# Load buffers turned into a six-slot rotating pool, with new column splits, new engine orders and a fold of the last row group on the scalar engine

A Trainium2 kernel in Tile, reviewed for correctness before it was run.

## The reference

~~~python
import numpy as np
def setup_inputs():
    batch, dim = 1024, 4096
    p = np.random.rand(batch, dim).astype(np.float32) + 1e-8
    p = p / np.sum(p, axis=-1, keepdims=True)
    q = np.random.rand(batch, dim).astype(np.float32) + 1e-8
    q = q / np.sum(q, axis=-1, keepdims=True)
    return {"p": p, "q": q}
def reference(p: np.ndarray, q: np.ndarray) -> np.ndarray:
    m = 0.5 * (p + q)
    kl_pm = np.sum(p * np.log(p / (m + 1e-8) + 1e-8), axis=-1)
    kl_qm = np.sum(q * np.log(q / (m + 1e-8) + 1e-8), axis=-1)
    return (0.5 * (kl_pm + kl_qm)).astype(np.float32)
import numpy as _np_drawn
_drawn = setup_inputs
def setup_inputs():
    _np_drawn.random.seed(12609776)
    return _drawn()
~~~

## The kernel before

This version passed the check below.

~~~python
from contextlib import ExitStack
import concourse.bass as bass
import concourse.tile as tile
from concourse import bass_utils, mybir
from concourse.masks import make_identity
from concourse._compat import with_exitstack
SHIFT = 6634.0
TINY = 1e-30
MMN = 512
SW = (1536, 1536)
AW = 256
AB_BUFS = 5
C_BUFS = 4
LOADS = [
    [512, 256, 832, 960, 768, 768],
    [512, 896, 832, 768, 1088],
    [1280, 1408, 1408],
    [1152, 1408, 1536],
    [1280, 1536, 1280],
    [1408, 1408, 1280],
    [256, 1536, 1536, 768],
    [2048, 2048],
]
LOGS = [
    [512, 256, 832, 960, 768, 768],
    [512, 896, 832, 768, 1088],
    [1280, 1408, 1408],
    [1152, 1408, 1536],
    [1280, 1536, 1280],
    [1408, 1408, 1280],
    [256, 1536, 1536, 768],
    [768, 1024, 896, 512, 512, 384],
]
PRODUCTS = [
    [512, 256, 832, 1728, 768],
    [512, 896, 832, 1856],
    [1280, 1408, 1408],
    [1152, 1408, 1536],
    [1280, 1536, 1280],
    [1408, 1408, 1280],
    [1792, 1536, 768],
    [768, 1024, 896, 512, 512, 384],
]
SUMS = [
    [512, 256, 448, 384, 384, 384, 960, 768],
    [512, 896, 832, 768, 1088],
    [1280, 1408, 1408],
    [1152, 1408, 1536],
    [1280, 1536, 1280],
    [1408, 1408, 1280],
    [256, 1536, 1280, 1024],
    [1536, 1408, 1152],
]
HW = 2
SPLIT = 5
APART = 6
FUSED_M = 1
FUSED_S = 4
ACT_ORDER = """
p0 q0 c0 p1 q1 c1 p2 q2 c2 c3 p3 q3 c4 c5 p4 q4 c6 q5 c7 q6 c8 q7 c9 q8 c10 q9 c11 q10 c12
q11 c13 q12 c14 q13 c15 q14 c16 q15 c17 q16 c18 c19 q17 q18 c20 c21 q19 c22 q20 c23 q21
c24 c25 q22 c26 q23 q24 c27 q25 c28 q26 c29 q27 q28 c30 q29 c31 q30 q31 q32 A7
"""
PE_ORDER = """
W22 F2 F3 X0 X1 F4 F5 X2 X3 F6 X4 X5 F7 F8 X6 F9 X7 F10 X8 F11 X9 F12 X10 X11 F13 W8 X12
F14 F15 X13 F16 X14 F17 X15 F18 X16 F19 X17 F20 X18 F21 X19 F22 X20 F23 X21 F24 F25 X22
F26 S25 X23 F27 F28 S26 X24 M21 F29 S27 M22 M23 F30 F31 M24 M25 W10 M26 W4 M27 M28
"""
DVE_ORDER = """
a0 a1 u0 x0 u1 x1 u2 u3 x2 x3 u4 u5 x4 x5 u6 x6 u7 x7 u8 x8 f0 u9 x9 u10 x10 u11 x11 u12
x12 u13 f1 x13 u14 x14 u15 x15 u16 x16 f2 u17 x17 u18 x18 u19 x19 f3 u20 x20 u21 x21 u22
f4 x22 u23 s25 x23 u24 s26 x24 m21 s27 f5 m22 s28 m23 s29 m24 f6 m25 s30 m26 s31 m27 m28
m29 f7
"""
@with_exitstack
def kernel_body(
    ctx: ExitStack,
    tc: tile.TileContext,
    p: bass.AP,
    q: bass.AP,
    out: bass.AP,
):
    nc = tc.nc
    P = nc.NUM_PARTITIONS
    Alu = mybir.AluOpType
    Act = mybir.ActivationFunctionType
    AX = mybir.AxisListType.X
    n_rows, n_cols = p.shape
    assert q.shape == (n_rows, n_cols)
    assert n_rows % P == 0
    n_rg = n_rows // P
    assert n_cols == 4096 and n_rg == 8
    fp32 = mybir.dt.float32
    fp16 = mybir.dt.float16
    pv = p.rearrange("(p g) d -> g p d", g=n_rg)
    qv = q.rearrange("(p g) d -> g p d", g=n_rg)
    ov = out.rearrange("(p g) -> p g", g=n_rg)
    def ranges(widths):
        r = []
        for g in range(n_rg):
            col = 0
            for w in widths[g]:
                r.append((g, col, w))
                col += w
            assert col == n_cols
        return r
    loads, logs, prods, parts = ranges(LOADS), ranges(LOGS), ranges(PRODUCTS), ranges(SUMS)
    assert loads[:HW] == logs[:HW] == prods[:HW] == parts[:HW]
    split = loads[HW][1]
    NL, NM, NS = len(logs), len(prods), len(parts)
    def overlap(a, b):
        return a[0] == b[0] and a[1] < b[1] + b[2] and b[1] < a[1] + a[2]
    def apart(r):
        return r[0] >= APART
    small = ctx.enter_context(tc.tile_pool(name="small", bufs=1))
    lnp = ctx.enter_context(tc.tile_pool(name="lnp", bufs=AB_BUFS))
    mid = ctx.enter_context(tc.tile_pool(name="mid", bufs=C_BUFS))
    psp = [
        ctx.enter_context(tc.tile_pool(name=f"psp{k}", bufs=1, space=bass.MemoryType.PSUM))
        for k in range(2)
    ]
    psa = ctx.enter_context(tc.tile_pool(name="psa", bufs=2, space=bass.MemoryType.PSUM))
    ctx.enter_context(tc.manual_schedule())
    early = []
    for i in range(HW):
        t32 = small.tile([P, 2, loads[i][2]], fp32, tag=f"pq32_{i}")
        early.append(t32)
    data = []
    for g in range(n_rg):
        t16 = small.tile([P, 2, n_cols - (split if g == 0 else 0)], fp16, tag=f"pq{g}")
        data.append(t16)
    def pq(g, c0, w):
        if g == 0:
            for i in range(HW):
                if loads[i] == (g, c0, w):
                    return early[i]
            c0 -= split
            assert c0 >= 0
        return data[g][:, :, c0 : c0 + w]
    for i in range(HW):
        g, c0, w = loads[i]
        nc.sync.dma_start(out=early[i][:, 0, :], in_=pv[g, :, c0 : c0 + w])
        nc.scalar.dma_start(out=early[i][:, 1, :], in_=qv[g, :, c0 : c0 + w])
    warm = small.tile([P, 1], fp32, tag="warm")
    nc.vector.memset(warm, 1.0)
    nc.scalar.activation(out=warm, in_=warm, func=Act.Ln)
    def cast_loads(some):
        for g, c0, w in some:
            v = pq(g, c0, w)
            nc.gpsimd.dma_start(out=v[:, 0, :], in_=pv[g, :, c0 : c0 + w])
            nc.gpsimd.dma_start(out=v[:, 1, :], in_=qv[g, :, c0 : c0 + w])
    cast_loads(loads[HW : HW + 1])
    ident = small.tile([P, P], fp16, tag="ident")
    make_identity(nc, ident)
    ones = small.tile([P, AW], fp16, tag="ones")
    nc.vector.memset(ones, 1.0)
    zero = small.tile([P, P], fp16, tag="zero")
    nc.vector.memset(zero, 0.0)
    cast_loads(loads[HW + 1 :])
    half = small.tile([P, P], fp16, tag="half")
    nc.vector.tensor_scalar(
        out=half, in0=ident, scalar1=0.5, scalar2=0.0, op0=Alu.mult, op1=Alu.add
    )
    less = small.tile([P, P], fp16, tag="less")
    nc.vector.tensor_scalar(
        out=less, in0=ident, scalar1=-0.5, scalar2=0.0, op0=Alu.mult, op1=Alu.add
    )
    res = small.tile([P, n_rg], fp32, tag="res")
    run = small.tile([P, NS + NM + n_rg], fp32, tag="run")
    def order(text):
        return [(w[0], int(w[1:])) for w in text.split()]
    pe_order, act_order, dve_order = order(PE_ORDER), order(ACT_ORDER), order(DVE_ORDER)
    def fused(kind, i):
        return i >= NM - FUSED_M if kind == "m" else kind == "s" and i >= NS - FUSED_S
    def range_of(kind, i):
        return prods[i] if kind in "mM" else parts[i]
    adds = {g: [o for o in pe_order if o[0] in "XMS" and range_of(*o)[0] == g] for g in range(n_rg)}
    act_folds = ("A", n_rg - 1) in act_order
    chain = {}
    for g in range(n_rg):
        own = [o for o in dve_order if o == ("f", g) or (fused(*o) and range_of(*o)[0] == g)]
        if g < n_rg - 1 or act_folds:
            own = [o for o in own if o[0] != "f"] + [("f", g)]
        chain[g] = own
    ab, c, s, product, acc = {}, {}, {}, {}, {}
    state = {"used": 0, "last": {}, "sums": [], "open": set()}
    def next_run(o, g):
        before = state["last"].get(g, 0.0)
        if o == chain[g][-1]:
            return before, res[:, g : g + 1]
        k = state["used"]
        state["used"] += 1
        state["last"][g] = run[:, k : k + 1]
        return before, run[:, k : k + 1]
    def accumulator(g):
        if g not in acc:
            acc_t = psa.tile([P, MMN], fp32, tag="acc")
            acc[g] = acc_t
    def op_a(j):
        s32 = small.tile([P, parts[j][2]], fp32, tag=f"s32_{j}")
        nc.vector.tensor_tensor(
            out=s32, in0=early[j][:, 0, :], in1=early[j][:, 1, :], op=Alu.add
        )
        s[j] = s32
    def idle_matmuls(n):
        if not state["sums"]:
            g, weights, alone = 0, ident, True
        else:
            g, weights, alone = state["sums"][-1], zero, False
            assert g in state["open"], "no sum is open here"
        for _ in range(n):
            nc.tensor.matmul(
                out=acc[g][:, :AW], lhsT=weights, rhs=ones, start=alone, stop=alone
            )
    def op_F(j):
        g, c0, w = parts[j]
        k = (j - HW) % 2
        st = psp[k].tile([P, SW[k]], fp32, tag=f"s{k}")
        v = pq(g, c0, w)
        for b in range(0, w, MMN):
            m = min(MMN, w - b)
            for t in range(2):
                nc.tensor.matmul(
                    out=st[:, b : b + m],
                    lhsT=ident,
                    rhs=v[:, t, b : b + m],
                    start=t == 0,
                    stop=t == 1,
                )
        s[j] = st[:, :w]
    def logs_of_loads(i, which):
        g, c0, w = logs[i]
        (k,) = [k for k in range(NM) if overlap(prods[k], logs[i])]
        if k not in ab:
            ab_t = lnp.tile([P, 2, prods[k][2]], fp16, tag="ab")
            ab[k] = ab_t
        o = c0 - prods[k][1]
        nc.scalar.activation(
            out=ab[k][:, which, o : o + w],
            in_=pq(g, c0, w)[:, which, :],
            func=Act.Ln,
            bias=TINY,
            scale=SHIFT,
        )
    def op_p(i):
        assert i < SPLIT
        logs_of_loads(i, 0)
    def op_q(i):
        logs_of_loads(i, 1 if i < SPLIT else slice(0, 2))
    def op_c(j):
        w = parts[j][2]
        c_t = mid.tile([P, max(SW)], fp16, tag="c")
        nc.scalar.activation(
            out=c_t[:, :w], in_=s[j], func=Act.Ln, bias=SHIFT * 1e-8, scale=SHIFT * 0.5
        )
        c[j] = c_t[:, :w]
    def logs_of(j):
        (k,) = [k for k in range(NM) if overlap(prods[k], parts[j])]
        o = parts[j][1] - prods[k][1]
        return ab[k][:, :, o : o + parts[j][2]]
    def op_u(j):
        v = logs_of(j)
        nc.vector.tensor_tensor(
            out=v,
            in0=v,
            in1=c[j].unsqueeze(1).to_broadcast([P, 2, parts[j][2]]),
            op=Alu.subtract,
        )
    def op_x(j):
        v, u = logs_of(j), pq(*parts[j])
        into = v if j < HW else u
        nc.vector.tensor_tensor(out=into, in0=u, in1=v, op=Alu.mult)
        product["X", j] = into
    def op_m(k):
        g, c0, w = prods[k]
        u = pq(g, c0, w)
        if not fused("m", k):
            nc.vector.tensor_tensor(out=ab[k], in0=u, in1=ab[k], op=Alu.mult)
            product["M", k] = ab[k]
            return
        before, now = next_run(("m", k), g)
        nc.vector.tensor_tensor_reduce(
            out=ab[k], in0=u, in1=ab[k], scale=0.5, scalar=before,
            op0=Alu.mult, op1=Alu.add, accum_out=now,
        )
    def op_s(j):
        if not fused("s", j):
            nc.vector.tensor_tensor(out=c[j], in0=s[j], in1=c[j], op=Alu.mult)
            product["S", j] = c[j].unsqueeze(1)
            return
        before, now = next_run(("s", j), parts[j][0])
        nc.vector.tensor_tensor_reduce(
            out=c[j], in0=s[j], in1=c[j], scale=-0.5, scalar=before,
            op0=Alu.mult, op1=Alu.add, accum_out=now,
        )
    def add_up(kind, i):
        g, _, w = range_of(kind, i)
        accumulator(g)
        if (kind, i) == adds[g][0]:
            state["sums"].append(g)
            state["open"].add(g)
        if (kind, i) == adds[g][-1]:
            state["open"].discard(g)
        v = product[kind, i]
        todo = [(t, b) for t in range(v.shape[1]) for b in range(0, w, AW)]
        for n, (t, b) in enumerate(todo):
            m = min(AW, w - b)
            nc.tensor.matmul(
                out=acc[g][:, :m],
                lhsT=less if kind == "S" else half,
                rhs=v[:, t, b : b + m],
                start=(kind, i) == adds[g][0] and n == 0,
                stop=(kind, i) == adds[g][-1] and n == len(todo) - 1,
            )
    def op_A(g):
        folded = small.tile([P, 1], fp32, tag="folded")
        unused = small.tile([P, AW], fp16, tag="unused")
        nc.scalar.activation(out=unused, in_=acc[g][:, :AW], func=Act.Copy, accum_out=folded)
        state["folded"] = folded
    def op_f(g):
        if act_folds and g == n_rg - 1:
            nc.vector.tensor_tensor(
                out=res[:, g : g + 1], in0=state["folded"], in1=state["last"][g], op=Alu.add
            )
            return
        before, now = next_run(("f", g), g)
        if len(chain[g]) == 1:
            nc.vector.tensor_reduce(out=now, in_=acc[g][:, :AW], axis=AX, op=Alu.add)
            return
        junk = small.tile([P, AW], fp16, tag="junk")
        nc.vector.tensor_tensor_reduce(
            out=junk, in0=acc[g][:, :AW], in1=ones, scale=1.0, scalar=before,
            op0=Alu.mult, op1=Alu.add, accum_out=now,
        )
    def c_free(j):
        if not apart(parts[j]):
            return ("u", j)
        return ("s", j) if fused("s", j) else ("S", j)
    def ab_free(k):
        if apart(prods[k]):
            return [("m", k) if fused("m", k) else ("M", k)]
        return [("x", j) for j in range(NS) if overlap(prods[k], parts[j])]
    def product_of(i):
        (k,) = [k for k in range(NM) if overlap(prods[k], logs[i])]
        return k
    def after(kind, i):
        if kind == "F" and i - 2 >= HW:
            return [("s" if apart(parts[i - 2]) else "c", i - 2)]
        if kind == "q" and i < SPLIT:
            return [("p", i)]
        if kind in "pq" and product_of(i) >= AB_BUFS:
            return ab_free(product_of(i) - AB_BUFS)
        if kind == "c":
            return [("a" if i < HW else "F", i)] + ([c_free(i - C_BUFS)] if i >= C_BUFS else [])
        if kind == "x":
            return [("u", i)]
        if kind == "u":
            return [("c", i)] + [("q", k) for k in range(NL) if overlap(logs[k], parts[i])]
        if kind == "m":
            return [("q", k) for k in range(NL) if overlap(logs[k], prods[i])]
        if kind == "s":
            return [("c", i)]
        if kind in "XMS":
            g = range_of(kind, i)[0]
            return [(kind.lower(), i)] + ([("f", g - 2)] if g >= 2 else [])
        if kind == "W":
            return []
        if kind == "f":
            if act_folds and i == n_rg - 1:
                return chain[i][:-1] + [("A", i)]
            return chain[i][: chain[i].index(("f", i))] + adds[i]
        if kind == "A":
            return adds[i]
        return []
    accumulator(0)
    ops = dict(a=op_a, F=op_F, p=op_p, q=op_q, c=op_c, u=op_u, x=op_x, m=op_m, s=op_s, f=op_f, A=op_A)
    queues = [list(pe_order), list(act_order), list(dve_order)]
    emitted = set()
    while any(queues):
        moved = False
        for todo in queues:
            while todo and all(d in emitted for d in after(*todo[0])):
                kind, i = todo.pop(0)
                if kind == "W":
                    idle_matmuls(i)
                    moved = True
                    continue
                if kind in "XMS":
                    add_up(kind, i)
                else:
                    ops[kind](i)
                emitted.add((kind, i))
                moved = True
        assert moved, [todo[:1] for todo in queues]
    want = {("q", i) for i in range(NL)} | {("c", j) for j in range(NS)}
    want |= {("a" if j < HW else "F", j) for j in range(NS)}
    want |= {("s" if apart(parts[j]) else "x", j) for j in range(NS)}
    want |= {("u", j) for j in range(NS) if not apart(parts[j])}
    want |= {("m", k) for k in range(NM) if apart(prods[k])}
    want |= {(k.upper(), i) for k, i in want if k in "xms" and not fused(k, i)}
    want |= {("f", g) for g in range(n_rg)} | {("p", i) for i in range(SPLIT)}
    if act_folds:
        want.add(("A", n_rg - 1))
    assert emitted == want
    pe_order = [o for o in pe_order if o[0] != "W"]
    assert len(pe_order) + len(act_order) + len(dve_order) == len(want)
    nc.sync.dma_start(out=ov, in_=res)
_INS = ['p', 'q']
_OUTS = [((1024,), 'float32')]
def kernel(**inputs):
    import numpy as _np
    import concourse.bacc as _bacc
    import concourse.tile as _tile
    from concourse import mybir as _mybir
    from concourse.bass_utils import run_bass_kernel_spmd as _run
    nc = _bacc.Bacc("TRN2", target_bir_lowering=False, num_devices=1)
    arrays, args = {}, []
    for name in _INS:
        a = _np.ascontiguousarray(inputs[name])
        if a.dtype.kind in "iu":
            a = a.astype(_np.int64)
        arrays[f"in_{name}_dram"] = a
        args.append(nc.dram_tensor(f"in_{name}_dram", a.shape, _mybir.dt.from_np(a.dtype), kind="ExternalInput").ap())
    for i, (shape, dtype) in enumerate(_OUTS):
        dt = _mybir.dt.from_np(_np.dtype(dtype))
        args.append(nc.dram_tensor(f"out_{i}_dram", shape, dt, kind="ExternalOutput").ap())
    with _tile.TileContext(nc) as tc:
        kernel_body(tc, *args)
    r = _run(nc, [arrays], core_ids=[0])
    got = tuple(r.results[0][f"out_{i}_dram"] for i in range(len(_OUTS)))
    return got[0]
~~~

## The change

The kernel computes the Jensen-Shannon divergence of 1024 row pairs in eight row groups, with hand-written orders for the tensor, scalar and vector engines. This version replaces eight resident fp16 input tiles by a pool of six full-width tiles, and issues the loads of groups 6 and 7 once the sums of groups 0 and 1 have been issued. The freed space goes to wider log products and a fifth `c` buffer, and the column splits and orders are retuned. The last group's fold becomes one Identity activation whose bias is the running vector-engine sum, pre-scaled by 1/256, so its accumulator writes the final column directly.

~~~diff
--- before.py
+++ after.py
@@ -9,69 +9,69 @@
 MMN = 512
 SW = (1536, 1536)
 AW = 256
 AB_BUFS = 5
-C_BUFS = 4
+C_BUFS = 5
+DATA_BUFS = 6
 LOADS = [
-    [512, 256, 832, 960, 768, 768],
-    [512, 896, 832, 768, 1088],
-    [1280, 1408, 1408],
+    [576, 384, 864, 1088, 1184],
+    [1280, 1536, 1280],
     [1152, 1408, 1536],
-    [1280, 1536, 1280],
-    [1408, 1408, 1280],
-    [256, 1536, 1536, 768],
+    [1024, 1024, 1024, 1024],
+    [1024, 1024, 1024, 1024],
+    [2048, 640, 128, 768, 512],
+    [1280, 1280, 1536],
     [2048, 2048],
 ]
 LOGS = [
-    [512, 256, 832, 960, 768, 768],
-    [512, 896, 832, 768, 1088],
-    [1280, 1408, 1408],
+    [576, 384, 864, 1088, 1184],
+    [1280, 1536, 1280],
     [1152, 1408, 1536],
-    [1280, 1536, 1280],
+    [2048, 2048],
+    [2048, 2048],
     [1408, 1408, 1280],
-    [256, 1536, 1536, 768],
-    [768, 1024, 896, 512, 512, 384],
+    [1280, 1280, 1536],
+    [1152, 1024, 768, 512, 256, 256, 128],
 ]
 PRODUCTS = [
-    [512, 256, 832, 1728, 768],
-    [512, 896, 832, 1856],
-    [1280, 1408, 1408],
+    [576, 384, 864, 1088, 1184],
+    [2816, 1280],
     [1152, 1408, 1536],
-    [1280, 1536, 1280],
-    [1408, 1408, 1280],
-    [1792, 1536, 768],
-    [768, 1024, 896, 512, 512, 384],
+    [2048, 2048],
+    [2048, 2048],
+    [2816, 1280],
+    [1280, 1280, 1536],
+    [1152, 1024, 768, 512, 256, 256, 128],
 ]
 SUMS = [
-    [512, 256, 448, 384, 384, 384, 960, 768],
-    [512, 896, 832, 768, 1088],
-    [1280, 1408, 1408],
+    [576, 384, 864, 768, 320, 1184],
+    [1280, 1536, 1280],
     [1152, 1408, 1536],
-    [1280, 1536, 1280],
+    [1024, 1024, 1024, 1024],
+    [1024, 1024, 1024, 1024],
     [1408, 1408, 1280],
-    [256, 1536, 1280, 1024],
-    [1536, 1408, 1152],
+    [1280, 1280, 1536],
+    [1536, 1408, 640, 512],
 ]
 HW = 2
-SPLIT = 5
+SPLIT = 7
 APART = 6
 FUSED_M = 1
-FUSED_S = 4
+FUSED_S = 5
 ACT_ORDER = """
-p0 q0 c0 p1 q1 c1 p2 q2 c2 c3 p3 q3 c4 c5 p4 q4 c6 q5 c7 q6 c8 q7 c9 q8 c10 q9 c11 q10 c12
-q11 c13 q12 c14 q13 c15 q14 c16 q15 c17 q16 c18 c19 q17 q18 c20 c21 q19 c22 q20 c23 q21
-c24 c25 q22 c26 q23 q24 c27 q25 c28 q26 c29 q27 q28 c30 q29 c31 q30 q31 q32 A7
+p0 q0 c0 p1 q1 c1 p2 q2 c2 p3 q3 c3 c4 p4 q4 c5 p5 q5 c6 p6 q6 c7 q7 c8 q8 c9 q9 c10 q10
+c11 c12 q11 c13 c14 q12 c15 c16 q13 c17 c18 q14 c19 q15 c20 c21 q16 c22 q17 c23 q18 c24
+q19 c25 q20 c26 q21 c27 q22 c28 q23 c29 q24 q25 q26 q27 A7
 """
 PE_ORDER = """
-W22 F2 F3 X0 X1 F4 F5 X2 X3 F6 X4 X5 F7 F8 X6 F9 X7 F10 X8 F11 X9 F12 X10 X11 F13 W8 X12
-F14 F15 X13 F16 X14 F17 X15 F18 X16 F19 X17 F20 X18 F21 X19 F22 X20 F23 X21 F24 F25 X22
-F26 S25 X23 F27 F28 S26 X24 M21 F29 S27 M22 M23 F30 F31 M24 M25 W10 M26 W4 M27 M28
+W22 F2 X0 X1 F3 F4 X2 F5 X3 X4 F6 X5 F7 X6 F8 F9 X7 F10 X8 X9 F11 F12 X10 F13 W8 F14 X11
+F15 X12 F16 X13 F17 X14 F18 X15 F19 X16 X17 F20 F21 X18 X19 F22 X20 F23 X21 F24 S23 F25
+X22 M16 F26 M17 S24 W6 F27 M18 F28 M19 F29 W4 M20 W4 M21 W3 M22 M23 M24
 """
 DVE_ORDER = """
-a0 a1 u0 x0 u1 x1 u2 u3 x2 x3 u4 u5 x4 x5 u6 x6 u7 x7 u8 x8 f0 u9 x9 u10 x10 u11 x11 u12
-x12 u13 f1 x13 u14 x14 u15 x15 u16 x16 f2 u17 x17 u18 x18 u19 x19 f3 u20 x20 u21 x21 u22
-f4 x22 u23 s25 x23 u24 s26 x24 m21 s27 f5 m22 s28 m23 s29 m24 f6 m25 s30 m26 s31 m27 m28
-m29 f7
+a0 a1 u0 x0 u1 x1 u2 x2 u3 u4 x3 x4 u5 x5 u6 f0 x6 u7 x7 u8 x8 u9 x9 f1 u10 x10 u11 x11
+u12 u13 x12 x13 f2 u14 u15 x14 x15 u16 u17 x16 x17 f3 u18 u19 x18 x19 u20 f4 x20 u21 x21
+u22 s23 x22 m16 s24 m17 s25 f5 m18 s26 m19 s27 m20 s28 m21 s29 m22 m23 m24 m25 f6
 """
 @with_exitstack
 def kernel_body(
     ctx: ExitStack,
@@ -112,8 +112,9 @@
         return a[0] == b[0] and a[1] < b[1] + b[2] and b[1] < a[1] + a[2]
     def apart(r):
         return r[0] >= APART
     small = ctx.enter_context(tc.tile_pool(name="small", bufs=1))
+    datap = ctx.enter_context(tc.tile_pool(name="datap", bufs=DATA_BUFS))
     lnp = ctx.enter_context(tc.tile_pool(name="lnp", bufs=AB_BUFS))
     mid = ctx.enter_context(tc.tile_pool(name="mid", bufs=C_BUFS))
     psp = [
         ctx.enter_context(tc.tile_pool(name=f"psp{k}", bufs=1, space=bass.MemoryType.PSUM))
@@ -124,40 +125,38 @@
     early = []
     for i in range(HW):
         t32 = small.tile([P, 2, loads[i][2]], fp32, tag=f"pq32_{i}")
         early.append(t32)
-    data = []
-    for g in range(n_rg):
-        t16 = small.tile([P, 2, n_cols - (split if g == 0 else 0)], fp16, tag=f"pq{g}")
-        data.append(t16)
+    data = {}
     def pq(g, c0, w):
         if g == 0:
             for i in range(HW):
                 if loads[i] == (g, c0, w):
                     return early[i]
-            c0 -= split
-            assert c0 >= 0
+            assert c0 >= split
         return data[g][:, :, c0 : c0 + w]
     for i in range(HW):
         g, c0, w = loads[i]
         nc.sync.dma_start(out=early[i][:, 0, :], in_=pv[g, :, c0 : c0 + w])
         nc.scalar.dma_start(out=early[i][:, 1, :], in_=qv[g, :, c0 : c0 + w])
     warm = small.tile([P, 1], fp32, tag="warm")
     nc.vector.memset(warm, 1.0)
     nc.scalar.activation(out=warm, in_=warm, func=Act.Ln)
-    def cast_loads(some):
-        for g, c0, w in some:
-            v = pq(g, c0, w)
-            nc.gpsimd.dma_start(out=v[:, 0, :], in_=pv[g, :, c0 : c0 + w])
-            nc.gpsimd.dma_start(out=v[:, 1, :], in_=qv[g, :, c0 : c0 + w])
-    cast_loads(loads[HW : HW + 1])
+    def op_L(i):
+        g, c0, w = loads[i]
+        if g not in data:
+            t16 = datap.tile([P, 2, n_cols], fp16, tag="pq")
+            data[g] = t16
+        v = pq(g, c0, w)
+        nc.gpsimd.dma_start(out=v[:, 0, :], in_=pv[g, :, c0 : c0 + w])
+        nc.gpsimd.dma_start(out=v[:, 1, :], in_=qv[g, :, c0 : c0 + w])
+    op_L(HW)
     ident = small.tile([P, P], fp16, tag="ident")
     make_identity(nc, ident)
     ones = small.tile([P, AW], fp16, tag="ones")
     nc.vector.memset(ones, 1.0)
     zero = small.tile([P, P], fp16, tag="zero")
     nc.vector.memset(zero, 0.0)
-    cast_loads(loads[HW + 1 :])
     half = small.tile([P, P], fp16, tag="half")
     nc.vector.tensor_scalar(
         out=half, in0=ident, scalar1=0.5, scalar2=0.0, op0=Alu.mult, op1=Alu.add
     )
@@ -179,9 +178,10 @@
     chain = {}
     for g in range(n_rg):
         own = [o for o in dve_order if o == ("f", g) or (fused(*o) and range_of(*o)[0] == g)]
         if g < n_rg - 1 or act_folds:
-            own = [o for o in own if o[0] != "f"] + [("f", g)]
+            last = ("A" if act_folds and g == n_rg - 1 else "f", g)
+            own = [o for o in own if o[0] != "f"] + [last]
         chain[g] = own
     ab, c, s, product, acc = {}, {}, {}, {}, {}
     state = {"used": 0, "last": {}, "sums": [], "open": set()}
     def next_run(o, g):
@@ -279,19 +279,20 @@
             product["M", k] = ab[k]
             return
         before, now = next_run(("m", k), g)
         nc.vector.tensor_tensor_reduce(
-            out=ab[k], in0=u, in1=ab[k], scale=0.5, scalar=before,
+            out=ab[k], in0=u, in1=ab[k], scale=0.5 * share(g), scalar=before,
             op0=Alu.mult, op1=Alu.add, accum_out=now,
         )
     def op_s(j):
         if not fused("s", j):
             nc.vector.tensor_tensor(out=c[j], in0=s[j], in1=c[j], op=Alu.mult)
             product["S", j] = c[j].unsqueeze(1)
             return
-        before, now = next_run(("s", j), parts[j][0])
+        g = parts[j][0]
+        before, now = next_run(("s", j), g)
         nc.vector.tensor_tensor_reduce(
-            out=c[j], in0=s[j], in1=c[j], scale=-0.5, scalar=before,
+            out=c[j], in0=s[j], in1=c[j], scale=-0.5 * share(g), scalar=before,
             op0=Alu.mult, op1=Alu.add, accum_out=now,
         )
     def add_up(kind, i):
         g, _, w = range_of(kind, i)
@@ -311,19 +312,17 @@
                 rhs=v[:, t, b : b + m],
                 start=(kind, i) == adds[g][0] and n == 0,
                 stop=(kind, i) == adds[g][-1] and n == len(todo) - 1,
             )
+    def share(g):
+        return 1.0 / AW if act_folds and g == n_rg - 1 else 1.0
     def op_A(g):
-        folded = small.tile([P, 1], fp32, tag="folded")
         unused = small.tile([P, AW], fp16, tag="unused")
-        nc.scalar.activation(out=unused, in_=acc[g][:, :AW], func=Act.Copy, accum_out=folded)
-        state["folded"] = folded
+        before, now = next_run(("A", g), g)
+        nc.scalar.activation(
+            out=unused, in_=acc[g][:, :AW], func=Act.Identity, bias=before, accum_out=now
+        )
     def op_f(g):
-        if act_folds and g == n_rg - 1:
-            nc.vector.tensor_tensor(
-                out=res[:, g : g + 1], in0=state["folded"], in1=state["last"][g], op=Alu.add
-            )
-            return
         before, now = next_run(("f", g), g)
         if len(chain[g]) == 1:
             nc.vector.tensor_reduce(out=now, in_=acc[g][:, :AW], axis=AX, op=Alu.add)
             return
@@ -365,17 +364,19 @@
             return [(kind.lower(), i)] + ([("f", g - 2)] if g >= 2 else [])
         if kind == "W":
             return []
         if kind == "f":
-            if act_folds and i == n_rg - 1:
-                return chain[i][:-1] + [("A", i)]
             return chain[i][: chain[i].index(("f", i))] + adds[i]
         if kind == "A":
-            return adds[i]
+            return chain[i][:-1] + adds[i]
+        if kind == "L":
+            g = loads[i][0] - DATA_BUFS
+            return adds[g] if g >= 0 else []
         return []
     accumulator(0)
-    ops = dict(a=op_a, F=op_F, p=op_p, q=op_q, c=op_c, u=op_u, x=op_x, m=op_m, s=op_s, f=op_f, A=op_A)
-    queues = [list(pe_order), list(act_order), list(dve_order)]
+    ops = dict(a=op_a, F=op_F, p=op_p, q=op_q, c=op_c, u=op_u, x=op_x, m=op_m, s=op_s, f=op_f, A=op_A, L=op_L)
+    load_order = [("L", i) for i in range(HW + 1, len(loads))]
+    queues = [load_order, list(pe_order), list(act_order), list(dve_order)]
     emitted = set()
     while any(queues):
         moved = False
         for todo in queues:
@@ -399,10 +400,10 @@
     want |= {("m", k) for k in range(NM) if apart(prods[k])}
     want |= {(k.upper(), i) for k, i in want if k in "xms" and not fused(k, i)}
     want |= {("f", g) for g in range(n_rg)} | {("p", i) for i in range(SPLIT)}
     if act_folds:
-        want.add(("A", n_rg - 1))
-    assert emitted == want
+        want = want - {("f", n_rg - 1)} | {("A", n_rg - 1)}
+    assert {o for o in emitted if o[0] != "L"} == want and not load_order
     pe_order = [o for o in pe_order if o[0] != "W"]
     assert len(pe_order) + len(act_order) + len(dve_order) == len(want)
     nc.sync.dma_start(out=ov, in_=res)
 _INS = ['p', 'q']
~~~

## The check

The check is the build for the chip, then a run in the instruction-level simulator with its race detector on. The run must end, and the outputs must be finite and agree with the reference within bounds. The ways it can end:

A. it passes
B. a data race: two accesses to the same memory (SBUF, PSUM or DRAM) that nothing orders, a PSUM bank conflict among them
C. a semaphore race: a wait that different increments can meet, or an increment or clear that is not ordered with a wait and can change what the wait sees
D. deadlock or hang: instructions wait on each other for ever, whether the build finds the cycle, the simulator stops, or the run times out
E. NaN or inf turns up in an output or on the way
F. wrong values: finite, but they differ from the reference by more than the check allows
G. a read of memory that was never written or still holds another tile's data, or an access out of bounds
H. the build refuses the kernel: no space, an operand or instruction that the hardware rules do not allow, or a check of the builder such as low-precision accumulation
I. the chip stops the program with an error

## The review, before the run

**Tables.** Every row of `LOADS`, `LOGS`, `PRODUCTS` and `SUMS` adds to 4096. The counts are 29, 28, 26 and 30. The first two ranges agree (576, 384), so the `HW` assertion holds. Each log lies in one product (1280+1536=2816, 1408+1408=2816). Each part of groups 0 to 5 lies in one product (768+320=1088). The `(k,) =` unpackings succeed. The orders hold 62+66+72=200 operations and `want` also has 200.

**Rotating `pq` slots.** Groups 0 to 5 take the six slots. `L24` (group 6) waits for `adds[0]` = X0..X5, and `L27` (group 7) for X6..X8. Those matmuls are the last readers of `data[0]` and `data[1]`: x follows u, which follows c and q, and c follows F. No later operation names these tiles, so Tile can order the new DMAs behind every old accessor. The Pool queue carries nothing after `L24` that X5 needs, so this wait cannot close a cycle.

**Loads before their readers.** `after` gives p, q and F no dependency on L, so this rests on emission order. The load queue is served first in each pass. Hand emission puts L24..L26 in pass 6 and L27, L28 in pass 8. F23 and q18 come in pass 13, and F26 and q21 in pass 15. No `KeyError` and no read of an unloaded range results.

**Unwritten bytes.** Columns 0..959 of `data[0]` are never written. `pq` returns `early` for those two ranges and asserts `c0 >= split` otherwise, so they are never read. Groups 6 and 7 load every column.

**`ab` slots.** `ab_free(0)` names only x0, although X0 also reads `ab[0]`. X0 is emitted in pass 3 and p5, which opens product 5, in pass 4. The pair X1/q7 is equally safe. Later products wait for x or M; q26 and q27 wait for M19 and M20, emitted earlier in the same pass 16.

**`c` slots.** With five buffers, c28 waits for S23 and c29 for S24, both emitted by then. Earlier ones wait for u.

**PSUM.** Two tiles of 1536 fp32 take six banks and the two accumulators take two, eight in all. F25..F29 wait for s23..s27, the second readers of the s tiles. `acc` reuse waits for `f(g-2)`. W8, W6 and the last W entries find groups 2, 6 and 7 open. Each group's first matmul covers all 256 columns with `start`, and these idle matmuls add zero. S23 opening group 6 before X22 closes group 5 touches another bank.

**Progress.** The emission ends in pass 17 with all queues empty and `load_order` consumed, so neither `assert moved` nor the final assertion fires.

**Space.** 6×16384 + 5×11264 + 5×3072 + about 14400 is about 184 KB per partition, under the roughly 208 KiB that the Trainium skill's SBUF page gives as usable.

**Fold.** `chain[7]` is s26, s27, s28, s29, m25, A7. The scales are ±0.5/256, and summing `acc + bias` over 256 columns restores the running sum exactly once. s25 belongs to group 6, where `share` is 1. A7 waits for `chain[i][:-1] + adds[i]`. It writes `res[:, 7:8]`, and f0..f6 write the other columns, so all of `res` is defined. The Trainium skill's activation-table page says the accumulator adds the fp32 results, bias included.

**Least trusted place.** With `scale=-0.5 * share(g)` the fp16 `out` of the fused reductions falls to about 5e-7, which is subnormal. Only `accum_out` is used, and the skill's VectorE page gives fp32 internal arithmetic. Even if the rounded output were summed, the error would be about 1.7e-8·√4096·256 ≈ 3e-4 on results near 0.1. A second doubt is the number of semaphores the recycled load must wait on, which Tile generates as for any rotating load tile.

Chances: A 87%, B 2%, C 1%, D 2%, E 1%, F 3%, G 2%, H 2%, I 0%.

Forecast: A

## The result

The version passed the check. It also gave the right result on a Trainium2 chip.

## Why

**Recycled `pq` slots.** Group 6 is the seventh tile in a six-slot pool, so it needs a released slot, and it takes that of `data[0]`, the first to be released here. `op_x` leaves its product in the input tile (`into = v if j < HW else u`), so the last readers of the tiles of groups 0 and 1 are their X matmuls. The rule `return adds[g] if g >= 0 else []` holds `L24` until X0..X5 are emitted and `L27` until X6..X8 are.

All readers of the old tile therefore stand in the code before the new tile's first write, and Tile adds the semaphores. A rule naming the `x` operations would have put that write ahead of matmuls still reading the slot (not run).

**Loads before use.** `after` gives F, p and q no edge to L. The orders supply it:
- F7 follows X5 in `PE_ORDER`. c7, u7 and x7 need F7, so X7 falls in a later pass than X5. The load queue is first in each pass, so L24..L26 are out before F23, which follows X7.
- F11 follows X8, and X11 needs x11, which needs c11. X11 therefore falls in a later pass than X8, with L27 and L28 emitted in between. F26 follows X11.
- q18 stands behind c23, and q21 behind c26.

Without such a chain, an F23 emitted before L24 would have found no `data[6]`, and the build would have stopped (not run).

**No cycle through the Pool queue.** Behind L24's wait stand only L25..L28, the loads of groups 6 and 7. X5 and X8, with everything ahead of them in `PE_ORDER`, use groups 0 to 2, whose loads were queued earlier.

**`ab` slots with products kept in `ab`.** `ab_free(0)` names x0 only, yet X0 also reads `ab[0]`. The order closes this: X0 precedes F5, c5 needs F5, and p5 follows c5. Likewise X1 precedes F7, c7 needs F7, and q7 follows c7.

**PSUM.** Two 1536-column fp32 tiles fill six banks and two accumulators fill the other two. S23 opens group 6 before X22 closes group 5, but group 6 uses the accumulator that f4 released. Each `W` entry finds its group open, or runs alone before any sum has begun.

**The fold.** `chain[7]` is s26, s27, s28, s29, m25, A7. Both fused forms scale by `share(g)`, which is 1/256 for group 7 and a power of two. The activation adds `before` in each of 256 columns, so the running sum comes back once. Without `share` in `op_s`, those four terms would count 256 times in 128 of the 1024 rows (not run). `want - {("f", n_rg - 1)} | {("A", n_rg - 1)}` subtracts first, so the final assertion matches.

**Space.** Six input tiles, five `ab` and five `c` slots and the small tiles come to about 184 KB. Eight full-width inputs would come to about 217 KB, above the roughly 208 KiB that the Trainium skill's SBUF page calls usable (not run).

**Not settled.** Only pass results are shown. They do not say by how much the values agree, whether the fused reductions sum before or after rounding to fp16, or whether the version is faster.

## On a chip

A simulator pass leaves open how the hardware rounds the very small fp16 outputs of the scaled reductions and how its accumulator sums the biased columns; the reported chip run gave the right result, so neither spoiled that run, but it does not show how either is done. The Trainium skill's activation-table page says the accumulator adds fp32 results along the free dimension; nothing shown gives the error margin on the chip.

## The review in hindsight

The forecast was right. The step that decided it was the rotating `pq` pool: "Those matmuls are the last readers of `data[0]` and `data[1]`". It was tied to `adds[g]`, and the review also checked that "The Pool queue carries nothing after `L24` that X5 needs".

The fold was closed with numbers: the full chain of group 7, the 1/256 scale and the 256 columns. The doubt about small fp16 outputs was estimated at about 3e-4 and left at a low chance, which the passing run supports.

One argument could have been firmer. For loads before readers and for the `ab` slots, the review relies on pass numbers from a hand simulation. The same facts follow from the order strings, the rules in `after` and the load queue's first place in each pass: X0 precedes F5, which c5 needs and p5 follows, and F23 follows X7, which cannot share a pass with X5. That form can be rechecked without replaying the emission.

## What to carry to other kernels

When resident buffers become a rotating pool, find the true last reader of each slot, including later readers of results written in place, and check that the new first write stands behind it in code order. Where a needed dependency is missing from the rules, look for a chain in the hand-written orders that supplies it. When a running sum enters as a per-element bias, check that every contributor is divided by the number of columns summed.
